# A change to a kernel

A Trainium2 kernel in Tile for eight cores. Each change is traced through the code before it is run; then its result is given, and at the end why.

## The inputs

From the reference program:

~~~python
D_MODEL = 2048
BATCH = 1
SEQ = 512
DEPTH = 2
N_MIXERS = 2
N_FOX_LAYERS = (DEPTH + 1) // 2
N_RET_LAYERS = DEPTH // 2
FOX_HEAD_DIM = 128
FOX_HEADS = D_MODEL // FOX_HEAD_DIM
FOX_WIDTH = FOX_HEADS * FOX_HEAD_DIM
FOX_BLOCK = 128
FOX_IN_COLS = 4 * FOX_WIDTH + FOX_HEADS
RET_QK_DIM = 256
RET_HEADS = D_MODEL // RET_QK_DIM
RET_V_DIM = 2 * RET_QK_DIM
RET_QK_WIDTH = RET_HEADS * RET_QK_DIM
RET_V_WIDTH = RET_HEADS * RET_V_DIM
RET_CHUNK = 128
RET_IN_COLS = 2 * RET_QK_WIDTH + 2 * RET_V_WIDTH
ROPE_BASE = 10000.0
LN_EPS = 1e-5
GN_EPS = 1e-6
QK_EPS = 1e-6
DEEPNORM_ALPHA = (2.0 * DEPTH) ** 0.25
DEEPNORM_BETA = (8.0 * DEPTH) ** -0.25
kernel_name = "fox_retnet_interleaved_deepnorm"
_drawn_inputs = setup_float32
def setup_float32(seed: int = 0) -> dict:
    key = jax.random.key(0)
    ks = jax.random.split(key, 10)
    std_in = D_MODEL ** -0.5
    fox_col_scale = jnp.ones((FOX_IN_COLS,), jnp.float32).at[2 * FOX_WIDTH:3 * FOX_WIDTH].set(DEEPNORM_BETA)
    ret_col_scale = jnp.ones((RET_IN_COLS,), jnp.float32).at[
        2 * RET_QK_WIDTH:2 * RET_QK_WIDTH + RET_V_WIDTH].set(DEEPNORM_BETA)
    x = jax.random.normal(ks[0], (BATCH, SEQ, D_MODEL), jnp.float32)
    fox_w_in = jax.random.normal(ks[1], (N_FOX_LAYERS, D_MODEL, FOX_IN_COLS), jnp.float32) * std_in * fox_col_scale
    fox_b_f = 3.0 + 0.5 * jax.random.normal(ks[2], (N_FOX_LAYERS, FOX_HEADS), jnp.float32)
    fox_q_gain = 1.0 + 0.02 * jax.random.normal(ks[3], (N_FOX_LAYERS, FOX_HEAD_DIM), jnp.float32)
    fox_k_gain = 1.0 + 0.02 * jax.random.normal(ks[4], (N_FOX_LAYERS, FOX_HEAD_DIM), jnp.float32)
    fox_w_out = (jax.random.normal(ks[5], (N_FOX_LAYERS, FOX_WIDTH, D_MODEL), jnp.float32)
                 * (FOX_WIDTH ** -0.5) * DEEPNORM_BETA)
    ret_w_in = jax.random.normal(ks[6], (N_RET_LAYERS, D_MODEL, RET_IN_COLS), jnp.float32) * std_in * ret_col_scale
    ret_w_out = (jax.random.normal(ks[7], (N_RET_LAYERS, RET_V_WIDTH, D_MODEL), jnp.float32)
                 * (RET_V_WIDTH ** -0.5) * DEEPNORM_BETA)
    ln_gain = 1.0 + 0.02 * jax.random.normal(ks[8], (DEPTH, D_MODEL), jnp.float32)
    ln_bias = 0.02 * jax.random.normal(ks[9], (DEPTH, D_MODEL), jnp.float32)
    return {"x": x, "fox_w_in": fox_w_in, "fox_b_f": fox_b_f, "fox_q_gain": fox_q_gain,
            "fox_k_gain": fox_k_gain, "fox_w_out": fox_w_out, "ret_w_in": ret_w_in,
            "ret_w_out": ret_w_out, "ln_gain": ln_gain, "ln_bias": ln_bias}
def setup_float32(seed=0):
    import zlib
    import numpy as np
    out = dict(_drawn_inputs(seed))
    spreads = {}
    factors = {'fox_b_f': 55.256, 'fox_q_gain': 31.324, 'fox_k_gain': 87.062}
    for name, (base, spread) in spreads.items():
        noise = np.random.default_rng([zlib.crc32(name.encode()), seed]).standard_normal(out[name].shape)
        drawn = base * np.exp(spread * noise) if base else spread * noise
        out[name] = __import__('jax').numpy.asarray(drawn.astype(out[name].dtype))
    for name, factor in factors.items():
        out[name] = (out[name] * factor).astype(out[name].dtype)
    return out
def setup_inputs():
    return {k: jnp.asarray(v).astype(jnp.bfloat16) for k, v in setup_float32(0).items()}
~~~

## The kernel

This version passes the check below. Parts that the changes do not touch are left out, as marked.

~~~python
from contextlib import ExitStack
import ml_dtypes
import numpy as np
import concourse.bass as bass
from concourse import mybir
F = mybir.ActivationFunctionType
A = mybir.AluOpType
X = mybir.AxisListType.X
BF = mybir.dt.bfloat16
F32 = mybir.dt.float32
FR = mybir.dt.float32r
ALPHA = 4.0 ** 0.25
AXES = ("core_a", "core_b", "hbm")
def input_shard_spec():
    return {
        "x": (None, None, AXES),
        "fox_w_out": (None, None, AXES),
        "ret_w_out": (None, AXES, None),
    }
def _tables():
    p = np.arange(128)
    ident = np.eye(128)
# ... lines 23 to 28 left out
    hsel[[1, 33], 128:256] = 1.0
    packed = np.concatenate([mask, selj, hsel], axis=1).astype(ml_dtypes.bfloat16)
    blk = (p[:, None] % 16 == p[None, :] % 16).astype(np.float32) / 2048
    f32pack = np.concatenate([ident.astype(np.float32), blk], axis=1)
    inv = 10000.0 ** (-np.arange(0, 256, 2, dtype=np.float64) / 256)
    ang = (np.arange(512, dtype=np.float32)[None, :] * inv.astype(np.float32)[:, None]).astype(np.float64)
    cs = np.stack([np.cos(ang), np.sin(ang)], axis=1).astype(np.float32)
    lg = np.log1p(-np.exp2(-5.0 - np.arange(8)))
    d = np.arange(512)[None, :] - p[:, None]
    dec = np.where(d >= 0, np.exp(np.maximum(d, 0)[None] * lg[:, None, None]), 0.0) / 16.0
    return ident.astype(ml_dtypes.bfloat16), packed, f32pack, cs, dec.reshape(8 * 128, 512).astype(np.float32)
class Later:
    def __init__(self):
        self.q = []
    def add(self, ns, fn):
        self.q.append([ns, fn])
    def tick(self, ns):
        for e in self.q:
            e[0] -= ns
        due = [e for e in self.q if e[0] <= 0]
        self.q = [e for e in self.q if e[0] > 0]
        for e in due:
            e[1]()
    def flush(self):
        self.tick(1e9)
later = Later()
def _weave(main, side):
    for need in side:
        while need > 0:
            got = next(main, None)
            if got is None:
                break
            later.tick(got)
            need -= got
    return main
def _mix(main, side):
    for need in side:
        yield 500
        while need > 0:
            got = next(main, None)
            if got is None:
                break
            need -= got
            yield got
    yield from main
def _drain(gen):
    for got in gen:
        later.tick(got)
def kernel(tc, ins, outs):
    E = mybir.EngineType
    later.q.clear()
    with tc.manual_schedule(engines={E.PE, E.Activation, E.DVE}):
        _kernel(tc, ins, outs)
def _kernel(tc, ins, outs):
    nc = tc.nc
    PE, ACT, DVE, POOL, SP = nc.tensor, nc.scalar, nc.vector, nc.gpsimd, nc.sync
# ... lines 85 to 91 left out
    SYNC = mybir.DependencyInfo(mybir.DependencyClass.Sync, mybir.DependencyReason.DATA)
    loads = []
    def load(dst, src, depth=2):
        i = SP.dma_start(out=dst, in_=src)
        if len(loads) >= depth:
            tc.add_manual_dep(i.ins, loads[-depth].ins.name, SYNC, reason="paced loads")
        loads.append(i)
        return i
    GROUPS = [list(range(8))]
    with ExitStack() as es:
        cp = es.enter_context(tc.sbuf_pool(name="const", bufs=1))
        wp = es.enter_context(tc.sbuf_pool(name="work", bufs=2))
# ... lines 104 to 111 left out
        def acc(shape=(128, 512), dt=F32):
            return pacc.tile(list(shape), dt, name="acc")
        def sc(shape=(128, 512), dt=F32):
            return psc.tile(list(shape), dt, name="sc")
        def tr(shape=(128, 512), dt=BF):
            return ptr.tile(list(shape), dt, name="tr")
        def sm(shape=(128, 512), dt=F32):
            return psm.tile(list(shape), dt, name="sm")
        def flat(t):
            return t[:].rearrange("p a b -> p (a b)")
        wf = fwp.tile([128, 16, 4, 256], BF, name="wf")
        xT = [fp.tile([128, 8, 2, 256], BF, name=f"xT{b}") for b in range(2)]
        yT = [fp.tile([128, 8, 2, 256], BF, name=f"yT{b}") for b in range(2)]
        x4 = fp.tile([128, 4, 256], BF, name="x4")
        xv = ins["x"][0].rearrange("(k p) c -> p k c", p=128)
        identt = cp.tile([128, 128], BF, name="ident")
        ident = identt[:]
        SP.dma_start(out=x4[:, 0:2, :], in_=xv[:, 0:2, :])
        ACT.dma_start(out=ident, in_=ident_d[:])
        ACT.preload_act_table_set("natural_log_exp_and_others")
        pid = SP.partition_id()
        wcol = bass.ds(pid * 256, 256)
        wi4 = ins["fox_w_in"][0][:, 0:8192].rearrange("(k p) (g c) -> k p g c", p=128, g=4)
        KS = list(range(0, 16, 2)) + list(range(1, 16, 2))
        wff = fp.tile([128, 16, 2], BF, name="wff")
        wfl = {}
        def load_wf(ns, depth=5):
            for n in ns:
                kk = KS[n]
                wfl[kk] = load(wf[:, kk, :, :], wi4[kk][:, :, wcol], depth=depth)
        load_wf(range(4))
        SP.dma_start(out=x4[:, 2:4, :], in_=xv[:, 2:4, :])
        dum = wp.tile([128, 512], BF, name="dum", tag="dum", bufs=1)
        DVE.memset(dum[:], 0.0)
        pk = cp.tile([128, 512], BF, name="pk")
        cmask, selj, hselb = pk[:, 0:128], pk[0:8, 128:256], pk[0:34, 256:512]
        fpk = cp.tile([128, 256], F32, name="fpk")
        identf, blkf = fpk[:, 0:128], fpk[:, 128:256]
        gqb = cp.tile([128, 2], BF, name="gqb")
        gqk = cp.tile([128, 1], F32, name="gqk")
        bfl = cp.tile([2, 1], BF, name="bfl")
        bff = cp.tile([2, 1], F32, name="bff")
        lgb = cp.tile([128, 2, 2], BF, name="lgb")
        lg = cp.tile([128, 2, 2], F32, name="lg")
        hsel = cp.tile([34, 256], FR, name="hsel")
        identr = cp.tile([128, 128], FR, name="identr")
        def load_small():
            apid = ACT.partition_id()
            i = ACT.dma_start(out=pk[:], in_=packed_d[:])
            tc.add_manual_dep(i.ins, wfl[KS[7]].ins.name, SYNC, reason="paced loads")
            ACT.dma_start(out=fpk[:], in_=f32_d[:])
            for i, nm in enumerate(("fox_q_gain", "fox_k_gain")):
                ACT.dma_start(out=gqb[:, i:i + 1], in_=ins[nm][0].rearrange("(p o) -> p o", o=1))
            ACT.dma_start(out=bfl[:], in_=ins["fox_b_f"].rearrange("o h -> h o")[bass.ds(apid * 2, 2), :])
            for i, nm in enumerate(("ln_gain", "ln_bias")):
                ACT.dma_start(out=lgb[:, i, :], in_=ins[nm][0, bass.ds(apid * 256, 256)].rearrange("(t p) -> p t", p=128))
        def prep_small():
            DVE.tensor_copy(bff[:], bfl[:])
            DVE.tensor_copy(hsel[:], hselb)
            DVE.tensor_copy(identr[:], ident)
            DVE.scalar_tensor_tensor(gqk[:], gqb[:, 0:1], 128.0 ** -0.5, gqb[:, 1:2], A.mult, A.mult)
            DVE.tensor_scalar(gqk[:], gqk[:], 128.0, None, A.mult)
            DVE.tensor_copy(lg[:], lgb[:])
        def const_col(v, name):
            t = cp.tile([128, 1], F32, name=name)
            DVE.memset(t[:], v)
            return t
        c_rms = const_col(128.0 * 1e-6, "c_rms")
        c_ln = const_col(1e-5, "c_ln")
        c_gn = const_col(1e-6, "c_gn")
        ones = cp.tile([128, 128], F32, name="ones")
        DVE.memset(ones[:], 1.0)
        onesr = cp.tile([128, 128], FR, name="onesr")
        DVE.tensor_copy(onesr[:], ones[:])
        wo = cp.tile([128, 16, 256], BF, name="wo")
        wr = cp.tile([128, 16, 2, 256], BF, name="wr")
        wv = cp.tile([128, 16, 512], BF, name="wv")
        cst = cp.tile([128, 2, 512], F32, name="cst")
        dec = cp.tile([128, 512], F32, name="dec")
        g2 = cp.tile([128, 2, 256], F32, name="g2")
        g2l = cp.tile([8, 2, 256], BF, name="g2l")
# ... lines 193 to 195 left out
        def load_rest():
            for k in range(0, 16, 4):
                load(wo[:, k:k + 4, :], wov[:, k:k + 4, :])
            load(cst[:], cs_d[:])
            for g in range(2):
                for k in range(0, 16, 4):
                    load(wr[:, k:k + 4, g, :], rw[:, k:k + 4, g * 2048:(g + 1) * 2048][:, :, wcol])
            for k in range(0, 16, 2):
                load(wv[:, k:k + 2, :], rw[:, k:k + 2, 4096:8192][:, :, vcol])
            load(dec[:], dec_d[bass.ds(pid * 128, 128), :])
            for i, nm in enumerate(("ln_gain", "ln_bias")):
                load(g2l[:, i, :], ins[nm][1].rearrange("(j f) -> j f", j=8))
        hT = [cp.tile([128, 8, 2, 256], BF, name=f"hT{b}") for b in range(2)]
        st = [cp.tile([128, 8, 4], F32, name=f"st{b}") for b in range(2)]
        hr = [cp.tile([128, 256], BF, name=f"hr{q}") for q in range(4)]
        class Exchange:
            def __init__(self, cc):
                self.cc, self.it = cc, iter(cc.sems)
            def __call__(self, dst, src, after=None, **kw):
                s = next(self.it)
                inc = self.cc.remote_dma_broadcast_einops(dst, src, remote_sem=s, **kw)
                if after is not None:
                    tc.add_manual_dep(self.cc.last_trigger.ins, after.ins.name, SYNC, reason="send order")
                self.cc.wait_inc(s, inc, acquire=[dst])
        def chain(*gens):
            for g in gens:
                yield from g
        xo = [fp.tile([128, 2, 256], BF, name=f"xo{b}") for b in range(2)]
        qT = [fp.tile([128, 2, 256], FR, name=f"qT{b}") for b in range(2)]
        kT = [fp.tile([128, 2, 256], FR, name=f"kT{b}") for b in range(2)]
        sg = [fp.tile([128, 2, 256], BF, name=f"sg{b}") for b in range(2)]
        vf = [fp.tile([128, 2, 256], BF, name=f"vf{b}") for b in range(2)]
        cb = [fp.tile([2, 256], F32, name=f"cb{b}") for b in range(2)]
        ch = [fp.tile([34, 256], FR, name=f"ch{b}") for b in range(2)]
        hown = [cp.tile([128, 2, 256], BF, name=f"ho{b}") for b in range(2)]
        rq = [cp.tile([128, 2, 256], BF, name="rq0")]
        rk = [cp.tile([128, 2, 256], BF, name="rk0")]
        rv = [cp.tile([128, 2, 512], BF, name="rv0")]
        rg = [cp.tile([128, 4, 256], BF, name="rg0")]
        for b in range(2):
            DVE.tensor_copy(ch[b][:], dum[0:34, 0:256])
        def silu1(src):
            hc = wp.tile([128, 512], F32, name="hc", tag="fa")
            DVE.tensor_scalar(hc[:], src, -40.0, None, A.max)
            return hc
        def silu2(dst, hc):
            e = wp.tile([128, 512], F32, name="sgm", tag="fb")
            ACT.activation(e[:], hc[:], F.Exp, scale=-1.0)
            ACT.activation(e[:], e[:], F.Ln, bias=1.0)
            ACT.activation(e[:], e[:], F.Exp, scale=-1.0)
            later.add(1600, lambda: DVE.tensor_tensor(dst, hc[:], e[:], A.mult))
        def silu(dst, src):
            silu2(dst, silu1(src))
        def x_in(b, xchg, after=None):
            t = tr([128, 2, 256])
            for kt in range(2):
                for r in range(2):
                    PE.transpose(t[:, kt, r * 128:(r + 1) * 128], x4[:, 2 * b + r, kt * 128:(kt + 1) * 128], ident)
                if b == 0:
                    DVE.tensor_copy(xo[b][:, kt, :], t[:, kt, :])
                    xchg(xT[b][:, :, kt, :], xo[b][:, kt, :], repeat="R p f -> S p R f")
            if b == 1:
                DVE.tensor_copy(xo[b][:], t[:])
                xchg(xT[b][:], xo[b][:], after=after, repeat="R p k f -> S p R k f")
        def xk(b, kk):
            return xT[b][:, kk // 2, kk % 2, :]
        pf = [None, None]
        def fox_f(b):
            p = sm([128, 2, 2])
            for r in range(2):
                for n, kk in enumerate(KS):
                    PE.matmul(p[:, r, :], xk(b, kk)[:, r * 128:(r + 1) * 128], wff[:, kk, :],
                              start=n == 0, stop=n == 15)
            fs = wp.tile([128, 2, 2], F32, name="fs")
            DVE.tensor_copy(fs[:], p[:])
            pf[b] = fs
        def fox_gate_cum(b):
            pt = sm([2, 256])
            for r in range(2):
                PE.matmul(pt[:, r * 128:(r + 1) * 128], pf[b][:, r, :], identf, start=True, stop=True)
            zb = wp.tile([2, 256], F32, name="zb", bufs=1)
            DVE.tensor_scalar(zb[:], pt[:], bff[:], None, A.add)
            az = wp.tile([2, 256], F32, name="az", bufs=1)
            ACT.activation(az[:], zb[:], F.Abs)
            ACT.activation(az[:], az[:], F.Exp, scale=-1.0)
            ACT.activation(az[:], az[:], F.Ln, bias=1.0)
            later.add(900, lambda: fox_cum(b, zb, az))
        def fox_cum(b, zb, az):
            lf = wp.tile([2, 256], F32, name="lf", bufs=1)
            DVE.scalar_tensor_tensor(lf[:], zb[:], 0.0, az[:], A.min, A.subtract)
            DVE.tensor_tensor_scan(cb[b][:], ones[0:2, 0:1].to_broadcast([2, 256]), lf[:],
                                   0.0 if b == 0 else cb[0][:, 255:256], A.mult, A.add)
            DVE.tensor_scalar(ch[b][0:2, :], cb[b][:], -1.0, None, A.mult)
            DVE.scalar_tensor_tensor(ch[b][32:34, :], cb[b][:], -1.0, ch[b][0:2, :].bitcast(F32), A.mult, A.subtract)
        def fox_norm1(a):
            sq = wp.tile([128, 512], FR, name="sq", tag="fc")
            ACT.activation(sq[:], flat(a), F.Square)
            return sq
        def fox_norm2(a, sq, dst, gain):
            ss = sc()
            PE.matmul(ss[:], onesr[:], sq[:], start=True, stop=True)
            rs = wp.tile([128, 512], F32, name="rs", tag="fd")
            ACT.activation(rs[:], ss[:], F.Ln, bias=c_rms[:])
            ACT.activation(rs[:], rs[:], F.Exp, scale=-0.5)
            def mul():
                if gain is not None:
                    DVE.scalar_tensor_tensor(flat(dst), flat(a), gain[:], rs[:], A.mult, A.mult)
                else:
                    DVE.tensor_tensor(flat(dst), flat(a), rs[:], A.mult)
            later.add(1200, mul)
        def fox_projA():
            accs = [acc([128, 2, 256]) for _ in range(4)]
            for n, kk in enumerate(KS):
                s, e = n == 0, n == 15
                for g in (0, 1, 3):
                    for h in range(2):
                        PE.matmul(accs[g][:, h, :], wf[:, kk, g, h * 128:(h + 1) * 128], xk(0, kk),
                                  start=s and h == 0, stop=e and h == 1, skip_group_check=True)
                for r in range(2):
                    PE.matmul(accs[2][:, r, :], xk(0, kk)[:, r * 128:(r + 1) * 128], wf[:, kk, 2, :],
                              start=s and r == 0, stop=e and r == 1, skip_group_check=True)
                if n == 9:
                    x_in(1, c1x, after=wfl[KS[12]])
            return accs
        def fox_sideA(accs):
            sk = fox_norm1(accs[1])
            sq = fox_norm1(accs[0])
            hc = silu1(flat(accs[3]))
            fox_f(0)
            fox_gate_cum(0)
            yield 500
            fox_norm2(accs[1], sk, kT[0], None)
            fox_norm2(accs[0], sq, qT[0], gqk)
            ACT.activation(flat(vf[0]), flat(accs[2]), F.Copy)
            yield 3300
            later.flush()
            yield from fox_attn(0, lambda: silu2(flat(sg[0]), hc))
            yield 2500
            yield from fox_out(0)
        def fox_projB():
            b = 1
            for g in (1, 0):
                a = acc([128, 2, 256])
                for n, kk in enumerate(KS):
                    for h in range(2):
                        PE.matmul(a[:, h, :], wf[:, kk, g, h * 128:(h + 1) * 128], xk(b, kk),
                                  start=n == 0 and h == 0, stop=n == 15 and h == 1, skip_group_check=True)
                    yield 262
                sq = fox_norm1(a)
                if g == 1:
                    fox_f(b)
                    ka, ks = a, sq
                    yield 900
                else:
                    fox_norm2(ka, ks, kT[b], None)
                    fox_gate_cum(b)
                    qa, qs = a, sq
            a = acc([128, 2, 256])
            for r in range(2):
                for n, kk in enumerate(KS):
                    PE.matmul(a[:, r, :], xk(b, kk)[:, r * 128:(r + 1) * 128], wf[:, kk, 2, :],
                              start=n == 0, stop=n == 15)
                    yield 131
                if r == 0:
                    fox_norm2(qa, qs, qT[b], gqk)
            ACT.activation(flat(vf[b]), flat(a), F.Copy)
        def fox_gateB():
            b = 1
            a = acc([128, 2, 256])
            for h in range(2):
                for n, kk in enumerate(KS):
                    PE.matmul(a[:, h, :], wf[:, kk, 3, h * 128:(h + 1) * 128], xk(b, kk),
                              start=n == 0, stop=n == 15)
                    yield 131
            silu(flat(sg[b]), flat(a))
        def fox_attn(b, mid=None):
            yo = fp.tile([128, 2, 256], BF, name=f"yo{b}")
            prs, pts = {}, {}
            def S(qi, h):
                nk = (2 * b + qi + 1) * 128
                s = sc()
                lq = qT[b][:, h, qi * 128:(qi + 1) * 128]
                hs = hsel[:, h * 128:(h + 1) * 128]
                parts = [(bb, 256 * bb, min(256, nk - 256 * bb)) for bb in range(b + 1)]
                for bb, o, n in parts:
                    PE.matmul(s[:, o:o + n], lq, kT[bb][:, h, 0:n], start=bb == 0, stop=False, skip_group_check=True)
                for bb, o, n in parts:
                    PE.matmul(s[:, o:o + n], hs, ch[bb][:, 0:n], start=False, stop=False, skip_group_check=True)
                PE.matmul(s[:, nk - 128:nk], ident, cmask, start=False, stop=True, skip_group_check=True)
                nm = wp.tile([128, 1], F32, name="nm")
                DVE.tensor_reduce(nm[:], s[:, 0:nk], X, A.max, negate=True)
                pr = wp.tile([128, 512], BF, name="pr")
                su = wp.tile([128, 1], F32, name="su")
                ACT.activation(pr[:, 0:nk], s[:, 0:nk], F.Exp, bias=nm[:], accum_out=su[:])
                prs[qi, h] = pr, su
            def T(qi, h):
                nk = (2 * b + qi + 1) * 128
                pr, su = prs[qi, h]
                rc = wp.tile([128, 1], F32, name="rc")
                DVE.reciprocal(rc[:], su[:])
                DVE.tensor_scalar(pr[:, 0:nk], pr[:, 0:nk], rc[:], None, A.mult)
                t = tr()
                for kb in range(nk // 128):
                    PE.transpose(t[:, kb * 128:(kb + 1) * 128], pr[:, kb * 128:(kb + 1) * 128], ident)
                pt = wp.tile([128, 512], BF, name="pt")
                DVE.tensor_copy(pt[:, 0:nk], t[:, 0:nk])
                pts[qi, h] = pt
            def V(h):
                later.flush()
                po = sm([128, 2, 128])
                for qi in range(2):
                    nk = 2 * b + qi + 1
                    for kb in range(nk):
                        PE.matmul(po[:, qi, :], vf[kb // 2][:, kb % 2, h * 128:(h + 1) * 128],
                                  pts[qi, h][:, kb * 128:(kb + 1) * 128], start=kb == 0, stop=kb == nk - 1)
                DVE.tensor_tensor(yo[:, h, :], po[:].rearrange("p a b -> p (a b)"), sg[b][:, h, :], A.mult)
                c1x(yT[b][:, :, h, :], yo[:, h, :], repeat="R p f -> S p R f")
            later.flush()
            S(0, 0)
            yield 300
            S(1, 0)
            yield 900
            T(0, 0)
            S(0, 1)
            yield 500
            T(1, 0)
            S(1, 1)
            if mid is not None:
                mid()
# ... lines 425 to 432 left out
        def fox_out(b):
            a = acc([128, 2, 256])
            z = wp.tile([128, 2, 256], FR, name="z", bufs=1)
            zq = wp.tile([128, 2, 256], FR, name="zq", tag="fc")
            for half in range(2):
                for ct in range(2):
                    for r in range(8):
                        kk = 2 * r + half
                        PE.matmul(a[:, ct, :], wo[:, kk, ct * 128:(ct + 1) * 128], yT[b][:, r, half, :],
                                  start=half == 0 and ct == 0 and r == 0, stop=half == 1 and r == 7,
                                  skip_group_check=True)
                    if half == 1:
                        DVE.scalar_tensor_tensor(z[:, ct, :], xo[b][:, ct, :], ALPHA, a[:, ct, :], A.mult, A.add)
                        ACT.activation(zq[:, ct, :], z[:, ct, :].bitcast(F32), F.Square)
            yield 1000
            ps = sm([128, 4, 2])
            for r in range(2):
                for i, t in enumerate((z, zq)):
                    for ct in range(2):
                        PE.matmul(ps[:, r * 2 + i, :], t[:, ct, r * 128:(r + 1) * 128], onesr[:, 0:2],
                                  start=ct == 0, stop=ct == 1, skip_group_check=True)
            so = wp.tile([128, 4], F32, name="so")
            DVE.tensor_copy(so[:], ps[:, :, 0])
            c1x(st[b][:], so[:], repeat="R p f -> S p R f")
            yield 2200
            s1 = wp.tile([128, 4], F32, name="s1")
            DVE.tensor_reduce(s1[:], st[b][:].rearrange("p r s -> p s r"), X, A.add)
            mr = wp.tile([128, 2, 2], F32, name="mr")
            s1v = s1[:].rearrange("p (r s) -> p r s", s=2)
            DVE.tensor_scalar(mr[:, 0, :], s1v[:, :, 0], -1.0 / 2048, None, A.mult)
            m2 = wp.tile([128, 2], F32, name="m2")
            DVE.tensor_tensor(m2[:], mr[:, 0, :], mr[:, 0, :], A.mult)
            DVE.scalar_tensor_tensor(m2[:], s1v[:, :, 1], 1.0 / 2048, m2[:], A.mult, A.subtract)
            ACT.activation(m2[:], m2[:], F.Ln, bias=c_ln[:])
            ACT.activation(mr[:, 1, :], m2[:], F.Exp, scale=-0.5)
            ms = []
            for i in range(2):
                for r in range(2):
                    m = wp.tile([128, 128], FR, name="mb", bufs=4)
                    DVE.tensor_scalar(m[:], ones[:], mr[:, i, r:r + 1], None, A.mult)
                    ms.append(m)
            yield 1200
            pb = sc([128, 2, 256])
            for i in range(2):
                for r in range(2):
                    PE.matmul(pb[:, i, r * 128:(r + 1) * 128], ms[2 * i + r][:], identr[:], start=True, stop=True)
            for ct in range(2):
                t1 = wp.tile([128, 256], F32, name="t1")
                DVE.tensor_tensor(t1[:], z[:, ct, :].bitcast(F32), pb[:, 0, :], A.add)
                DVE.scalar_tensor_tensor(t1[:], t1[:], lg[:, 0, ct:ct + 1], pb[:, 1, :], A.mult, A.mult)
                ACT.activation(hown[b][:, ct, :], t1[:], F.Identity, bias=lg[:, 1, ct:ct + 1])
                c1x(hT[b][:, :, ct, :], hown[b][:, ct, :], repeat="R p f -> S p R f")
        def residual(b):
            for r in range(2):
                t = tr([128, 256])
                for ct in range(2):
                    PE.transpose(t[:, ct * 128:(ct + 1) * 128], hown[b][:, ct, r * 128:(r + 1) * 128], ident)
                rs = wp.tile([128, 256], BF, name="rsd", bufs=4)
                DVE.tensor_scalar(rs[:], t[:], ALPHA, None, A.mult)
                c1x(hr[2 * b + r][:], rs[:], rearrange="R (S a) f -> S (R a) f")
        def hk(b, kk):
            return hT[b][:, kk // 2, kk % 2, :]
        def ret_qk(b):
            cs = cst[:, :, b * 256:(b + 1) * 256]
            for g, dst in ((0, rq[b]), (1, rk[b])):
# ... lines 498 to 503 left out
                ca = wp.tile([128, 2, 256], F32, name="ca", tag="fa")
                sa = wp.tile([128, 2, 256], F32, name="sa", tag="fb")
# ... lines 506 to 509 left out
        def ret_v(b):
            for r in range(2):
# ... lines 512 to 515 left out
                vs = wp.tile([128, 1], F32, name="vs")
                vt = wp.tile([128, 512], F32, name="vt", tag="fd")
                ACT.activation(vt[:], a[:], F.Copy, accum_out=vs[:])
                def centre(r=r, vs=vs, vt=vt):
                    DVE.tensor_scalar(vs[:], vs[:], -1.0 / 512, None, A.mult)
                    DVE.tensor_scalar(rv[b][:, r, :], vt[:], vs[:], None, A.add)
                later.add(600, centre)
        def ret_gate(b):
            for jj in range(2):
                a = acc([128, 2, 256])
                for i in range(2):
                    j = 2 * jj + i
                    for n, kk in enumerate(KS):
                        PE.matmul(a[:, i, :], wg[:, kk, j * 128:(j + 1) * 128], hk(b, kk), start=n == 0, stop=n == 15)
                        yield 131
                silu(rg[b][:, 2 * jj:2 * jj + 2, :].rearrange("p a b -> p (a b)"), flat(a))
        warm = sm()
        def keep_warm(n):
            for _ in range(n):
                PE.matmul(warm[:], dum[:, 0:128], dum[:], start=True, stop=True)
        keep_warm(4)
        shared = [t[:] for t in xT + yT + hT + st + hr]
        with tc.collective(replica_groups=GROUPS, shared_outs=shared, sems=17) as c1:
            c1x = Exchange(c1)
            x_in(0, c1x)
            keep_warm(8)
            load_wf(range(4, 5))
            tc.add_manual_dep(loads[-1].ins, c1.last_trigger.ins.name, SYNC, reason="load after send")
            load_wf(range(5, 10))
            load_small()
            load_wf(range(10, 16))
            load(wff[:], ins["fox_w_in"][0].rearrange("(k p) c -> p k c", p=128)[:, :, 8192:8208][:, :, bass.ds(pid * 2, 2)])
            load_rest()
            accs = fox_projA()
            prep_small()
            main = chain(fox_projB(), _mix(fox_gateB(), chain([3000], fox_attn(1))))
            _drain(_weave(main, fox_sideA(accs)))
            wctx.__exit__(None, None, None)
            rwp = es.enter_context(tc.sbuf_pool(name="retw", bufs=1, side="right", reuse_waits="tile"))
            wg = rwp.tile([128, 16, 512], BF, name="wg")
            w2 = rwp.tile([128, 4, 2048], BF, name="w2")
            for k in range(0, 16, 2):
                load(wg[:, k:k + 2, :], rw[:, k:k + 2, 8192:12288][:, :, vcol])
                if k == 0:
                    tc.add_manual_dep(loads[-1].ins, c1.last_trigger.ins.name, SYNC, reason="load after send")
            w2v = ins["ret_w_out"][0].rearrange("(j p) c -> p j c", p=128)
            for j in range(4):
                load(w2[:, j, :], w2v[:, j, :])
            def sideB():
                yield 4500
                yield from fox_out(1)
                yield 6000
                residual(0)
                yield 3000
                residual(1)
            _drain(_weave(chain(ret_qk(0), ret_v(0), ret_gate(0)), sideB()))
        fctx.__exit__(None, None, None)
        rp = es.enter_context(tc.sbuf_pool(name="ret", bufs=1, reuse_waits="tile"))
        rec = [rp.tile([128, 8, 256], BF, name=f"rec{q}") for q in range(4)]
        fin = [rp.tile([128, 2048], BF, name=f"fin{q}") for q in range(4)]
        rq.append(rp.tile([128, 2, 256], BF, name="rq1"))
        rk.append(rp.tile([128, 2, 256], BF, name="rk1"))
        rv.append(rp.tile([128, 2, 512], BF, name="rv1"))
        rg.append(rp.tile([128, 4, 256], BF, name="rg1"))
        def ret_scores(b, ss):
            for kb in range(2 * b + 2):
                q0 = max(0, kb * 128 - b * 256)
                s = sc([128, 256])
                for i in range(2):
                    PE.matmul(s[:, q0:256], rk[kb // 2][:, i, (kb % 2) * 128:(kb % 2 + 1) * 128],
                              rq[b][:, i, q0:256], start=i == 0, stop=i == 1)
                d0 = b * 256 + q0 - kb * 128
                sb = wp.tile([128, 256], BF, name="sb", bufs=4)
                DVE.tensor_tensor(sb[:, q0:256], s[:, q0:256], dec[:, d0:d0 + 256 - q0], A.mult)
                ss.append((sb, q0))
                yield 500
        def ret_pv(b, ss, res):
            later.flush()
            yr = rp.tile([128, 4, 256], BF, name="yr", bufs=2)
            sqs = []
            for jj in range(2):
# ... lines 597 to 603 left out
                sq = wp.tile([128, 2, 256], FR, name="rsq", tag="fc")
# ... lines 605 to 613 left out
            rstd = wp.tile([128, 2], F32, name="rstd")
# ... lines 615 to 617 left out
        def ret_out(b, r, res):
            q = 2 * b + r
            yr, rstd = res
            pt = rp.tile([128, 2048], BF, name="part", bufs=2)
# ... lines 622 to 637 left out
        def ret_ln(q):
            s2 = wp.tile([128, 2], F32, name="s2")
            zz = wp.tile([128, 256], F32, name="zz")
            jk = wp.tile([128, 256], F32, name="jk")
# ... lines 642 to 650 left out
            mv = wp.tile([128, 2], F32, name="mv")
            DVE.tensor_copy(mv[:], p2[:])
            m2 = wp.tile([128, 1], F32, name="m22")
# ... lines 654 to 657 left out
            fo = wp.tile([128, 256], BF, name="fo")
# ... lines 659 to 669 left out
            def side0():
                yield 1000
                ss = []
                yield from ret_scores(0, ss)
                yield 800
                yield from ret_pv(0, ss, r0)
# ... lines 676 to 691 left out
~~~

## The check

Each version is built for the chip and then run in the instruction-level simulator with its race detector on. The run must end, and the outputs must be finite and agree with the reference within bounds. A version can fail by a data race, a semaphore race, a deadlock, NaN or inf, wrong values, a read of memory that it has not written, or a refusal by the build. The simulator fills memory that was never written with NaN and refuses most reads of bytes that still belong to an earlier tile. Tile gives a tile its slot at its first write; tiles of one tag take their slots in the order in which the code first writes them, while other ready work may be reordered; a deadlock over slots is found when the kernel is built. The race detector takes semaphore waits and drains, with what follows from them, as order. Queue order serves between TensorE's matmuls and transposes, except in the row-tile case below; on another engine it does not order a compute instruction's write after an earlier compute instruction's read, whatever the distance. It also counts as data races, when nothing orders them, two engines on one PSUM bank and 32-partition quadrant, reads included; two matmuls from different row tiles of one tiling mode into one bank and quadrant; and two Pool instructions in which different Q7 cores both read or both write the same 16 partitions, the cores being counted from each operand's start partition. A wait on an engine's compute instruction covers its earlier compute instructions. Most reads of SBUF or PSUM bytes last written under another tensor's name are refused, padding included.

## Change 1, to the kernel above

~~~diff
--- before.py
+++ after.py
@@ -29,7 +29,7 @@
     hsel[[1, 33], 128:256] = 1.0
     packed = np.concatenate([mask, selj, hsel], axis=1).astype(ml_dtypes.bfloat16)
     blk = (p[:, None] % 16 == p[None, :] % 16).astype(np.float32) / 2048
-    f32pack = np.concatenate([ident.astype(np.float32), blk], axis=1)
+    f32pack = np.concatenate([np.triu(np.ones((128, 128))), np.ones((128, 128)), blk], axis=1).astype(np.float32)
     inv = 10000.0 ** (-np.arange(0, 256, 2, dtype=np.float64) / 256)
     ang = (np.arange(512, dtype=np.float32)[None, :] * inv.astype(np.float32)[:, None]).astype(np.float64)
     cs = np.stack([np.cos(ang), np.sin(ang)], axis=1).astype(np.float32)
@@ -91,7 +91,7 @@
     dec_d = nc.inline_tensor(dec_np, name="decay_tab")
     SYNC = mybir.DependencyInfo(mybir.DependencyClass.Sync, mybir.DependencyReason.DATA)
     loads = []
-    def load(dst, src, depth=2):
+    def load(dst, src, depth=3):
         i = SP.dma_start(out=dst, in_=src)
         if len(loads) >= depth:
             tc.add_manual_dep(i.ins, loads[-depth].ins.name, SYNC, reason="paced loads")
@@ -126,7 +126,7 @@
         xv = ins["x"][0].rearrange("(k p) c -> p k c", p=128)
         identt = cp.tile([128, 128], BF, name="ident")
         ident = identt[:]
-        SP.dma_start(out=x4[:, 0:2, :], in_=xv[:, 0:2, :])
+        ACT.dma_start(out=x4[:, 0:2, :], in_=xv[:, 0:2, :])
         ACT.dma_start(out=ident, in_=ident_d[:])
         ACT.preload_act_table_set("natural_log_exp_and_others")
         pid = SP.partition_id()
@@ -145,12 +145,13 @@
         DVE.memset(dum[:], 0.0)
         pk = cp.tile([128, 512], BF, name="pk")
         cmask, selj, hselb = pk[:, 0:128], pk[0:8, 128:256], pk[0:34, 256:512]
-        fpk = cp.tile([128, 256], F32, name="fpk")
-        identf, blkf = fpk[:, 0:128], fpk[:, 128:256]
+        fpk = cp.tile([128, 384], F32, name="fpk")
+        tri, blkf = fpk[:, 0:256], fpk[:, 256:384]
+        ones = fpk[:, 128:256]
         gqb = cp.tile([128, 2], BF, name="gqb")
         gqk = cp.tile([128, 1], F32, name="gqk")
-        bfl = cp.tile([2, 1], BF, name="bfl")
-        bff = cp.tile([2, 1], F32, name="bff")
+        bfl = cp.tile([128, 2], BF, name="bfl")
+        bff = cp.tile([128, 2, 2], F32, name="bff")
         lgb = cp.tile([128, 2, 2], BF, name="lgb")
         lg = cp.tile([128, 2, 2], F32, name="lg")
         hsel = cp.tile([34, 256], FR, name="hsel")
@@ -162,13 +163,15 @@
             ACT.dma_start(out=fpk[:], in_=f32_d[:])
             for i, nm in enumerate(("fox_q_gain", "fox_k_gain")):
                 ACT.dma_start(out=gqb[:, i:i + 1], in_=ins[nm][0].rearrange("(p o) -> p o", o=1))
-            ACT.dma_start(out=bfl[:], in_=ins["fox_b_f"].rearrange("o h -> h o")[bass.ds(apid * 2, 2), :])
+            ACT.dma_start(out=bfl[:], in_=ins["fox_b_f"][0:1, bass.ds(apid * 2, 2)].to_broadcast([128, 2]))
             for i, nm in enumerate(("ln_gain", "ln_bias")):
                 ACT.dma_start(out=lgb[:, i, :], in_=ins[nm][0, bass.ds(apid * 256, 256)].rearrange("(t p) -> p t", p=128))
         def prep_small():
-            DVE.tensor_copy(bff[:], bfl[:])
+            for r in range(2):
+                DVE.tensor_copy(bff[:, r, :], bfl[:])
             DVE.tensor_copy(hsel[:], hselb)
             DVE.tensor_copy(identr[:], ident)
+            DVE.tensor_copy(onesr[:], ones)
             DVE.scalar_tensor_tensor(gqk[:], gqb[:, 0:1], 128.0 ** -0.5, gqb[:, 1:2], A.mult, A.mult)
             DVE.tensor_scalar(gqk[:], gqk[:], 128.0, None, A.mult)
             DVE.tensor_copy(lg[:], lgb[:])
@@ -179,10 +182,7 @@
         c_rms = const_col(128.0 * 1e-6, "c_rms")
         c_ln = const_col(1e-5, "c_ln")
         c_gn = const_col(1e-6, "c_gn")
-        ones = cp.tile([128, 128], F32, name="ones")
-        DVE.memset(ones[:], 1.0)
         onesr = cp.tile([128, 128], FR, name="onesr")
-        DVE.tensor_copy(onesr[:], ones[:])
         wo = cp.tile([128, 16, 256], BF, name="wo")
         wr = cp.tile([128, 16, 2, 256], BF, name="wr")
         wv = cp.tile([128, 16, 512], BF, name="wv")
@@ -238,6 +238,15 @@
             hc = wp.tile([128, 512], F32, name="hc", tag="fa")
             DVE.tensor_scalar(hc[:], src, -40.0, None, A.max)
             return hc
+        def silu_steps(dst, hc):
+            e = wp.tile([128, 512], F32, name="sgm", tag="fb")
+            ACT.activation(e[:], hc[:], F.Exp, scale=-1.0)
+            yield
+            ACT.activation(e[:], e[:], F.Ln, bias=1.0)
+            yield
+            ACT.activation(e[:], e[:], F.Exp, scale=-1.0)
+            yield
+            DVE.tensor_tensor(dst, hc[:], e[:], A.mult)
         def silu2(dst, hc):
             e = wp.tile([128, 512], F32, name="sgm", tag="fb")
             ACT.activation(e[:], hc[:], F.Exp, scale=-1.0)
@@ -247,62 +256,64 @@
         def silu(dst, src):
             silu2(dst, silu1(src))
         def x_in(b, xchg, after=None):
+            if b == 0:
+                for kt, t in enumerate((tr([128, 256]), sm([128, 256], BF))):
+                    for r in range(2):
+                        PE.transpose(t[:, r * 128:(r + 1) * 128], x4[:, r, kt * 128:(kt + 1) * 128], ident)
+                    DVE.tensor_copy(xo[b][:, kt, :], t[:])
+                    xchg(xT[b][:, :, kt, :], xo[b][:, kt, :], repeat="R p f -> S p R f")
+                return
             t = tr([128, 2, 256])
             for kt in range(2):
                 for r in range(2):
                     PE.transpose(t[:, kt, r * 128:(r + 1) * 128], x4[:, 2 * b + r, kt * 128:(kt + 1) * 128], ident)
-                if b == 0:
-                    DVE.tensor_copy(xo[b][:, kt, :], t[:, kt, :])
-                    xchg(xT[b][:, :, kt, :], xo[b][:, kt, :], repeat="R p f -> S p R f")
-            if b == 1:
-                DVE.tensor_copy(xo[b][:], t[:])
-                xchg(xT[b][:], xo[b][:], after=after, repeat="R p k f -> S p R k f")
+            DVE.tensor_copy(xo[b][:], t[:])
+            xchg(xT[b][:], xo[b][:], after=after, repeat="R p k f -> S p R k f")
         def xk(b, kk):
             return xT[b][:, kk // 2, kk % 2, :]
         pf = [None, None]
-        def fox_f(b):
-            p = sm([128, 2, 2])
+        def fox_f_step(b, p, n, kk):
             for r in range(2):
-                for n, kk in enumerate(KS):
-                    PE.matmul(p[:, r, :], xk(b, kk)[:, r * 128:(r + 1) * 128], wff[:, kk, :],
-                              start=n == 0, stop=n == 15)
-            fs = wp.tile([128, 2, 2], F32, name="fs")
-            DVE.tensor_copy(fs[:], p[:])
-            pf[b] = fs
-        def fox_gate_cum(b):
+                PE.matmul(p[:, r, :], xk(b, kk)[:, r * 128:(r + 1) * 128], wff[:, kk, :],
+                          start=n == 0 and r == 0, stop=n == 15, skip_group_check=True)
+        def fox_logf(b, p):
+            zb = wp.tile([128, 2, 2], F32, name="zb", bufs=1)
+            DVE.tensor_tensor(zb[:], p[:], bff[:], A.add)
+            az = wp.tile([128, 2, 2], F32, name="az", bufs=1)
+            DVE.scalar_tensor_tensor(az[:], zb[:], -1.0, zb[:], A.mult, A.min)
+            ACT.activation(az[:], az[:], F.Exp)
+            ACT.activation(az[:], az[:], F.Ln, bias=1.0)
+            lf = wp.tile([128, 2, 2], F32, name="lf")
+            DVE.scalar_tensor_tensor(lf[:], zb[:], 0.0, az[:], A.min, A.subtract)
+            return lf
+        def fox_cum(b, lf):
             pt = sm([2, 256])
-            for r in range(2):
-                PE.matmul(pt[:, r * 128:(r + 1) * 128], pf[b][:, r, :], identf, start=True, stop=True)
-            zb = wp.tile([2, 256], F32, name="zb", bufs=1)
-            DVE.tensor_scalar(zb[:], pt[:], bff[:], None, A.add)
-            az = wp.tile([2, 256], F32, name="az", bufs=1)
-            ACT.activation(az[:], zb[:], F.Abs)
-            ACT.activation(az[:], az[:], F.Exp, scale=-1.0)
-            ACT.activation(az[:], az[:], F.Ln, bias=1.0)
-            later.add(900, lambda: fox_cum(b, zb, az))
-        def fox_cum(b, zb, az):
-            lf = wp.tile([2, 256], F32, name="lf", bufs=1)
-            DVE.scalar_tensor_tensor(lf[:], zb[:], 0.0, az[:], A.min, A.subtract)
-            DVE.tensor_tensor_scan(cb[b][:], ones[0:2, 0:1].to_broadcast([2, 256]), lf[:],
-                                   0.0 if b == 0 else cb[0][:, 255:256], A.mult, A.add)
+            PE.matmul(pt[:], lf[:, 0, :], tri, start=True, stop=False, skip_group_check=True)
+            PE.matmul(pt[:, 128:256], lf[:, 1, :], tri[:, 0:128], start=False, stop=True, skip_group_check=True)
+            prev = 0.0 if b == 0 else cb[0][:, 255:256]
+            DVE.tensor_scalar(cb[b][:], pt[:], prev, None, A.add)
             DVE.tensor_scalar(ch[b][0:2, :], cb[b][:], -1.0, None, A.mult)
             DVE.scalar_tensor_tensor(ch[b][32:34, :], cb[b][:], -1.0, ch[b][0:2, :].bitcast(F32), A.mult, A.subtract)
         def fox_norm1(a):
             sq = wp.tile([128, 512], FR, name="sq", tag="fc")
             ACT.activation(sq[:], flat(a), F.Square)
             return sq
-        def fox_norm2(a, sq, dst, gain):
+        def fox_ss(sq):
             ss = sc()
             PE.matmul(ss[:], onesr[:], sq[:], start=True, stop=True)
             rs = wp.tile([128, 512], F32, name="rs", tag="fd")
-            ACT.activation(rs[:], ss[:], F.Ln, bias=c_rms[:])
-            ACT.activation(rs[:], rs[:], F.Exp, scale=-0.5)
+            return ss, rs
+        def fox_norm2(a, ssrs, dst, gain, h, delay=600):
+            ss, rs = ssrs
+            cols = slice(h * 256, (h + 1) * 256)
+            ACT.activation(rs[:, cols], ss[:, cols], F.Ln, bias=c_rms[:])
+            ACT.activation(rs[:, cols], rs[:, cols], F.Exp, scale=-0.5)
             def mul():
                 if gain is not None:
-                    DVE.scalar_tensor_tensor(flat(dst), flat(a), gain[:], rs[:], A.mult, A.mult)
+                    DVE.scalar_tensor_tensor(dst[:, h, :], a[:, h, :], gain[:], rs[:, cols], A.mult, A.mult)
                 else:
-                    DVE.tensor_tensor(flat(dst), flat(a), rs[:], A.mult)
-            later.add(1200, mul)
+                    DVE.tensor_tensor(dst[:, h, :], a[:, h, :], rs[:, cols], A.mult)
+            later.add(delay, mul)
         def fox_projA():
             accs = [acc([128, 2, 256]) for _ in range(4)]
             for n, kk in enumerate(KS):
@@ -314,50 +325,65 @@
                 for r in range(2):
                     PE.matmul(accs[2][:, r, :], xk(0, kk)[:, r * 128:(r + 1) * 128], wf[:, kk, 2, :],
                               start=s and r == 0, stop=e and r == 1, skip_group_check=True)
-                if n == 9:
-                    x_in(1, c1x, after=wfl[KS[12]])
+                if n == 10:
+                    x_in(1, c1x, after=wfl[KS[14]])
             return accs
         def fox_sideA(accs):
             sk = fox_norm1(accs[1])
             sq = fox_norm1(accs[0])
             hc = silu1(flat(accs[3]))
-            fox_f(0)
-            fox_gate_cum(0)
+            pf = sm([128, 2, 2])
+            for n, kk in enumerate(KS):
+                fox_f_step(0, pf, n, kk)
+            lf = fox_logf(0, pf)
+            yield 300
+            sk = fox_ss(sk)
+            sq = fox_ss(sq)
             yield 500
-            fox_norm2(accs[1], sk, kT[0], None)
-            fox_norm2(accs[0], sq, qT[0], gqk)
+            fox_cum(0, lf)
+            for h in range(2):
+                fox_norm2(accs[1], sk, kT[0], None, h)
+                fox_norm2(accs[0], sq, qT[0], gqk, h)
+            yield 1500
+            later.flush()
             ACT.activation(flat(vf[0]), flat(accs[2]), F.Copy)
-            yield 3300
-            later.flush()
-            yield from fox_attn(0, lambda: silu2(flat(sg[0]), hc))
+            sgm = silu_steps(flat(sg[0]), hc)
+            yield from fox_attn(0, lambda: next(sgm, None))
             yield 2500
             yield from fox_out(0)
+        bnorm = []
         def fox_projB():
             b = 1
-            for g in (1, 0):
-                a = acc([128, 2, 256])
-                for n, kk in enumerate(KS):
+            pf = sm([128, 2, 2])
+            ka = acc([128, 2, 256])
+            for n, kk in enumerate(KS):
+                for h in range(2):
+                    PE.matmul(ka[:, h, :], wf[:, kk, 1, h * 128:(h + 1) * 128], xk(b, kk),
+                              start=n == 0 and h == 0, stop=n == 15 and h == 1, skip_group_check=True)
+                fox_f_step(b, pf, n, kk)
+                yield 312
+            ksq = fox_norm1(ka)
+            lf = fox_logf(b, pf)
+            qa = acc([128, 2, 256])
+            for n, kk in enumerate(KS):
+                for h in range(2):
+                    PE.matmul(qa[:, h, :], wf[:, kk, 0, h * 128:(h + 1) * 128], xk(b, kk),
+                              start=n == 0 and h == 0, stop=n == 15 and h == 1, skip_group_check=True)
+                yield 262
+                if n == 5:
+                    fox_cum(b, lf)
+                    ss = fox_ss(ksq)
                     for h in range(2):
-                        PE.matmul(a[:, h, :], wf[:, kk, g, h * 128:(h + 1) * 128], xk(b, kk),
-                                  start=n == 0 and h == 0, stop=n == 15 and h == 1, skip_group_check=True)
-                    yield 262
-                sq = fox_norm1(a)
-                if g == 1:
-                    fox_f(b)
-                    ka, ks = a, sq
-                    yield 900
-                else:
-                    fox_norm2(ka, ks, kT[b], None)
-                    fox_gate_cum(b)
-                    qa, qs = a, sq
+                        fox_norm2(ka, ss, kT[b], None, h)
+            bnorm.append((qa, fox_norm1(qa)))
+        def fox_vB():
+            b = 1
             a = acc([128, 2, 256])
             for r in range(2):
                 for n, kk in enumerate(KS):
                     PE.matmul(a[:, r, :], xk(b, kk)[:, r * 128:(r + 1) * 128], wf[:, kk, 2, :],
                               start=n == 0, stop=n == 15)
                     yield 131
-                if r == 0:
-                    fox_norm2(qa, qs, qT[b], gqk)
             ACT.activation(flat(vf[b]), flat(a), F.Copy)
         def fox_gateB():
             b = 1
@@ -368,7 +394,7 @@
                               start=n == 0, stop=n == 15)
                     yield 131
             silu(flat(sg[b]), flat(a))
-        def fox_attn(b, mid=None):
+        def fox_attn(b, mid=lambda: None):
             yo = fp.tile([128, 2, 256], BF, name=f"yo{b}")
             prs, pts = {}, {}
             def S(qi, h):
@@ -412,16 +438,18 @@
                 c1x(yT[b][:, :, h, :], yo[:, h, :], repeat="R p f -> S p R f")
             later.flush()
             S(0, 0)
+            mid()
             yield 300
             S(1, 0)
-            yield 900
+            mid()
+            yield 700
             T(0, 0)
             S(0, 1)
+            mid()
             yield 500
             T(1, 0)
             S(1, 1)
-            if mid is not None:
-                mid()
+            mid()
             yield 800
             V(0)
             yield 300
@@ -431,18 +459,17 @@
             yield 800
             V(1)
         def fox_out(b):
-            a = acc([128, 2, 256])
+            aa = [acc([128, 256]) for _ in range(2)]
             z = wp.tile([128, 2, 256], FR, name="z", bufs=1)
             zq = wp.tile([128, 2, 256], FR, name="zq", tag="fc")
             for half in range(2):
                 for ct in range(2):
                     for r in range(8):
                         kk = 2 * r + half
-                        PE.matmul(a[:, ct, :], wo[:, kk, ct * 128:(ct + 1) * 128], yT[b][:, r, half, :],
-                                  start=half == 0 and ct == 0 and r == 0, stop=half == 1 and r == 7,
-                                  skip_group_check=True)
+                        PE.matmul(aa[ct][:], wo[:, kk, ct * 128:(ct + 1) * 128], yT[b][:, r, half, :],
+                                  start=half == 0 and r == 0, stop=half == 1 and r == 7)
                     if half == 1:
-                        DVE.scalar_tensor_tensor(z[:, ct, :], xo[b][:, ct, :], ALPHA, a[:, ct, :], A.mult, A.add)
+                        DVE.scalar_tensor_tensor(z[:, ct, :], xo[b][:, ct, :], ALPHA, aa[ct][:], A.mult, A.add)
                         ACT.activation(zq[:, ct, :], z[:, ct, :].bitcast(F32), F.Square)
             yield 1000
             ps = sm([128, 4, 2])
@@ -469,7 +496,7 @@
             for i in range(2):
                 for r in range(2):
                     m = wp.tile([128, 128], FR, name="mb", bufs=4)
-                    DVE.tensor_scalar(m[:], ones[:], mr[:, i, r:r + 1], None, A.mult)
+                    DVE.tensor_scalar(m[:], ones, mr[:, i, r:r + 1], None, A.mult)
                     ms.append(m)
             yield 1200
             pb = sc([128, 2, 256])
@@ -529,6 +556,14 @@
                         PE.matmul(a[:, i, :], wg[:, kk, j * 128:(j + 1) * 128], hk(b, kk), start=n == 0, stop=n == 15)
                         yield 131
                 silu(rg[b][:, 2 * jj:2 * jj + 2, :].rearrange("p a b -> p (a b)"), flat(a))
+        def fox_attnB():
+            yield 700
+            qa, qsq = bnorm[0]
+            ss = fox_ss(qsq)
+            for h in range(2):
+                fox_norm2(qa, ss, qT[1], gqk, h)
+            yield 1600
+            yield from fox_attn(1)
         warm = sm()
         def keep_warm(n):
             for _ in range(n):
@@ -539,16 +574,14 @@
             c1x = Exchange(c1)
             x_in(0, c1x)
             keep_warm(8)
-            load_wf(range(4, 5))
-            tc.add_manual_dep(loads[-1].ins, c1.last_trigger.ins.name, SYNC, reason="load after send")
-            load_wf(range(5, 10))
+            load_wf(range(4, 10))
             load_small()
             load_wf(range(10, 16))
             load(wff[:], ins["fox_w_in"][0].rearrange("(k p) c -> p k c", p=128)[:, :, 8192:8208][:, :, bass.ds(pid * 2, 2)])
             load_rest()
             accs = fox_projA()
             prep_small()
-            main = chain(fox_projB(), _mix(fox_gateB(), chain([3000], fox_attn(1))))
+            main = chain(fox_projB(), _mix(chain(fox_vB(), fox_gateB()), fox_attnB()))
             _drain(_weave(main, fox_sideA(accs)))
             wctx.__exit__(None, None, None)
             rwp = es.enter_context(tc.sbuf_pool(name="retw", bufs=1, side="right", reuse_waits="tile"))
@@ -556,8 +589,6 @@
             w2 = rwp.tile([128, 4, 2048], BF, name="w2")
             for k in range(0, 16, 2):
                 load(wg[:, k:k + 2, :], rw[:, k:k + 2, 8192:12288][:, :, vcol])
-                if k == 0:
-                    tc.add_manual_dep(loads[-1].ins, c1.last_trigger.ins.name, SYNC, reason="load after send")
             w2v = ins["ret_w_out"][0].rearrange("(j p) c -> p j c", p=128)
             for j in range(4):
                 load(w2[:, j, :], w2v[:, j, :])
~~~

### Trace

1. The diff in order.
 - `f32pack` grows to [triu | ones | blk], 128 × 384 fp32.
 - `load` depth goes 2 to 3; the first `x4` load moves from SP to ACT.
 - `fpk` becomes 384 wide; `tri`, `ones`, `blkf` are views of it, and `identf` goes.
 - `bfl`/`bff` become [128, 2] and [128, 2, 2], loaded by a broadcast. `onesr` is filled in `prep_small`.
 - `silu_steps` is added. `x_in(0)` uses one `tr` tile and one `sm` tile.
 - `fox_f_step`, `fox_logf` and a matmul `fox_cum` replace the scan. `fox_norm2` is split by half, with `fox_ss` apart.
 - `fox_projA`'s `x_in(1)` moves to n == 10. `fox_sideA`, `fox_projB`, `fox_vB` and `fox_attnB` are reordered.
 - `mid` is called four times. `fox_out` takes two `acc` tiles. Two "load after send" edges are removed.

2. `ones` and `onesr`. `fpk` is written by `ACT.dma_start(out=fpk[:]...)` in `load_small`, and `DVE.tensor_copy(onesr[:], ones)` is in `prep_small`, traced after `fox_projA`. First read of `onesr` is `fox_ss` in `fox_sideA`, later still. `ones` in `fox_out` reads the same DMA bytes under the name `fpk`. The writer precedes each printed reader.

3. `fox_cum` values. `pt` [2, 256]: the first matmul with `tri` gives, for column c < 128, the sum of `lf[p, 0]` over p ≤ c, and for c ≥ 128 the whole block's total. The second adds the running sum of `lf[:, 1, :]` to columns 128 to 255, whose bits the first has set, so it accumulates. `prev` is `cb[0][:, 255:256]`, [2, 1]. This equals the old scan.

4. `fox_f_step` bits. At n = 0, r = 0 `start` clears the bank; r = 1 has start False and lands on clear bits, so it overwrites. At n = 7 both columns accumulate, at n = 15 both stop. The Trainium skill's PSUM page allows one `first_mm` per bank with disjoint columns. `az` = min(-z, z) = -|z|, so `Exp` and `Ln` with bias 1 give log(1+e^-|z|) as before.

5. Semaphores. Is 17 still the count of exchanges? `x_in(0)` 2, `x_in(1)` 1, `yT` 4, `st` 2, `hT` 4, `hr` 4: 17, matching `sems=17`.

6. `silu_steps`: three ACT steps, then the DVE product on the fourth `next`. `mid()` runs four times, after each `S`, so `sg[0]` is written before `V(0)`.

7. Slots of `sm`. The pool sizes are in unprinted lines, so the demand is counted instead. `keep_warm(4)` first writes `warm = sm()`. Then `x_in(0)` transposes into `sm([128, 256], BF)`. Then `keep_warm(8)` writes `warm` again. PE is under `tc.manual_schedule`, so its instructions are taken in code order. The x tile's first write comes while `warm` still has a later accessor: two `sm` slots are needed. Before the change, `x_in` used only `tr`, so one sufficed there.

8. Same tag in the weave. `fox_sideA` yields 300; `fox_projB` writes `pf` at n = 0 and yields 312. The side issues two `fox_ss` and yields 500; main runs n = 1 and n = 2 (624). Then `fox_cum(0, lf)` first writes `pt = sm([2, 256])`. `pf` of block 1 still has matmuls n = 3 to 15 behind it on PE and a DVE read after those. Again two live `sm` tiles. With one slot, `pt` waits for the release of `pf`, whose later matmuls stand behind `pt` on PE.

9. Tag `sc`. `sk = fox_ss(sk)` and `sq = fox_ss(sq)` write two `sc` tiles. The loop then puts on ACT: Ln k half 0, Ln q half 0, Ln k half 1, Ln q half 1. With one slot, q's matmul waits for the release of k's tile, which needs Ln k half 1, which stands behind Ln q half 0, which needs q's matmul. So two `sc` slots are needed. The old `fox_norm2` finished Ln for k before issuing q, so one could do.

10. Tag `acc`. `accs = [acc([128, 2, 256]) for _ in range(4)]`, all four written at n = 0 and all still accumulating at n = 15: four slots, each 2 × 256 × 4 = 2,048 bytes, a full bank. `tr` is written by `x_in` and by `T`, so it needs at least one.

11. Can all fit? 4 `acc` + 2 `sc` + 2 `sm` + 1 `tr` = 9 banks. PSUM has 8 banks of 2 KiB per partition, by the Trainium skill's PSUM page, and each tile is padded to a bank. The old order needed at least 4 + 1 + 1 + 1 = 7 on the printed lines, so it left one spare. The pool lines are unchanged and must fit 8, so either `sm` or `sc` (if not a larger need elsewhere) has one slot. Either choice closes one of the cycles of steps 7 to 9. The escape would be PE or ACT being reordered despite the manual schedule, or two of these names sharing slots in the unseen lines; nothing printed shows that.

12. Remaining places. `fox_out(0)` with two `acc` tiles: beside `qa` and `fox_vB`'s tile that makes four, and `vf`'s copy releases one before `fox_gateB` writes. `fc` holds `qsq` and `zq`, two of two. The removed load edges were pacing; the loads keep tile dependencies and depth edges. `x4` is split over two queues with disjoint rows. No further fault appears.

13. Weighing. Values, semaphores and first reads close. The bank count does not: the new code needs two `sm` and two `sc` tiles at once beside four `acc` and one `tr`. The most likely first meeting is `x_in(0)`'s `sm` tile against `warm`, a slot cycle that the build would find. The forecast is a deadlock, with some doubt because the pool lines are unseen.

Verdict before the run: it deadlocks (chance of passing: 27 in 100).

### Result

The version deadlocked.

~~~text
concourse.bass_interp.DeadlockException: Deadlock detected!
Tile sm_203 (needed by I-209, InstMatmult from kernel.py::262) is waiting for a slot of tag 'sm' (without tag= or offset=, a tile's tag is its name) of pool 'sm' (bufs=1); all of that tag's slots are held by sm_194.
If the tiles on a line above must be live at the same time, raise bufs= for their tag or give some of them another tag.
Core 0, ins I-210, InstMatmult from kernel.py::262 deadlocked waiting for instruction I-209, InstMatmult from kernel.py::262 to start in instruction I-210
Core 0, ins I-211, InstTensorCopy from kernel.py::263 deadlocked waiting for instruction I-210, InstMatmult from kernel.py::262 to complete in instruction I-211
Core 0, ins I-211, InstTensorCopy from kernel.py::263 deadlocked waiting for instruction I-209, InstMatmult from kernel.py::262 to complete in instruction I-211
Core 0, ins I-212, InstRemoteDMABroadcastHostgenTriggerAnt from kernel.py::216 deadlocked waiting for instruction I-211, InstTensorCopy from kernel.py::263 to complete in instruction I-212
Core 0, ins I-213, InstRemoteWaitInc from kernel.py::219 deadlocked waiting for instruction I-212, InstRemoteDMABroadcastHostgenTriggerAnt from kernel.py::216 to complete in instruction I-213
Core 0, ins I-214, InstMatmult from kernel.py::570 deadlocked waiting for instruction I-210, InstMatmult from kernel.py::262 to start in instruction I-214
Core 0, ins I-215, InstMatmult from kernel.py::570 deadlocked waiting for instruction I-214, InstMatmult from kernel.py::570 to start in instruction I-215
Core 0, ins I-216, InstMatmult from kernel.py::570 deadlocked waiting for instruction I-215, InstMatmult from kernel.py::570 to start in instruction I-216
Core 0, ins I-218, InstMatmult from kernel.py::570 deadlocked waiting fo
~~~

## Trying a fix

Steps 7 and 8 found it: `sm_194` is `warm`, `sm_203` is the second tile of `x_in(0)`, and pool `sm` has `bufs=1`. I-209 (line 262) waits while I-214 (line 570) stands behind I-210. Both collisions, this one and `pt` against block 1's `pf`, need another pool.

~~~diff
--- before.py
+++ after.py
@@ -258,5 +258,5 @@
         def x_in(b, xchg, after=None):
             if b == 0:
-                for kt, t in enumerate((tr([128, 256]), sm([128, 256], BF))):
+                for kt, t in enumerate((tr([128, 256]), sc([128, 256], BF))):
                     for r in range(2):
                         PE.transpose(t[:, r * 128:(r + 1) * 128], x4[:, r, kt * 128:(kt + 1) * 128], ident)
@@ -288,5 +288,5 @@
             return lf
         def fox_cum(b, lf):
-            pt = sm([2, 256])
+            pt = tr([2, 256], F32)
             PE.matmul(pt[:], lf[:, 0, :], tri, start=True, stop=False, skip_group_check=True)
             PE.matmul(pt[:, 128:256], lf[:, 1, :], tri[:, 0:128], start=False, stop=True, skip_group_check=True)
~~~

The `sc` pool is idle during `x_in(0)`. `tr` tiles are written and copied out without a yield between, so `pt` fits one slot. Block 1's `pf` is read before `V(0)` asks for `sm`: the yields before it draw 17 main steps, and the 17th follows `fox_logf`. The main risk is step 9: `sc` likely has two slots, but its pool line is left out. A race behind the deadlock is the smaller risk. Chance of passing: 77 in 100.

The patched version read memory that it had not written, or went out of bounds.

~~~text
concourse.bass_interp.WorkerFailure: Worker process crashed during simulation: 1 (exit code 1), 2 (exit code 1), 3 (exit code 1), 4 (exit code 1), 5 (exit code 1), 6 (exit code 1), 7 (exit code 1), 8 (exit code 1)
Worker 1 raised RuntimeError: Attempt to read data for sbuf tensor sg1_179 (id: 51) accessed memory that's uninitialized
(The other workers' errors are in this exception's `raised`, and on stderr.)
~~~

### A second try, on top of the first

The run shows the slot deadlock gone; an ordering fault that it hid now shows. Worker 1 reads `sg1_179`, which is `sg[1]`, unwritten. Its reader is `V(0)` of `fox_attn(1)`; its writer is `silu` at the end of `fox_gateB`. `_mix` runs pieces of 131 against the side's yields. Those before `V(0)`, 700, 1600, 300, 700, 500 and 800, draw 6 + 13 + 3 + 6 + 4 + 7 = 39 pieces. `chain(fox_vB(), fox_gateB())` has 64, and `silu` runs on the 65th call, so the read is traced before the write. The change put `fox_vB` into this mix and dropped the wait of 3000. At least 26 more calls must come before `V(0)`; its `later.flush()` then issues the product. The wait goes after block 1's `fox_norm2`, so `qa` is still released early.

~~~diff
--- before.py
+++ after.py
@@ -563,5 +563,5 @@
             for h in range(2):
                 fox_norm2(qa, ss, qT[1], gqk, h)
-            yield 1600
+            yield 5600
             yield from fox_attn(1)
         warm = sm()
~~~

A wait of 5600 draws 43 pieces, so 69 calls come before `V(0)` against the 65 needed; `vf[1]` is copied on the 33rd. Once the mixed generator is empty, the side simply goes on. No tile is held longer: `qa` and `qsq` are used before the wait, and `fox_attn(1)` overlaps the first block's attention less. What remains is a race or wrong values in parts that no run has yet reached. Chance of passing: 83 in 100.

The patched version passed the check.

The run bears out that the lengthened wait suffices for `sg[1]` and, with the first try's build, that the slots are granted; it was not made on a chip. The yields leave room for 69 calls, but only 65 are made: the 65th traces `silu`, finds the generator empty and ends the loop of the 800 yield. `qa` is not wholly used before the wait: its multiply is queued there with a delay of 600 and traced within the wait, as it was with 1600. Nor does the wait take overlap from the first block's attention, unless the three unprinted lines before its last `yield 800` hold a very long yield: its printed yields draw 23 main steps before `V(1)`, and `fox_projB` alone has 32. The wait cures the missing write, since `silu` is now traced before `V(0)` and Tile can order the two. It gives up part of the overlap of `fox_attn(1)` with `fox_vB` and `fox_gateB`; nothing but the sums of the yields keeps the order. Neither `sc` for the x tile nor `tr` for `pt` was tested alone.

## Why change 1 failed

Two rules decide. First, a tile asked for on PE while the tag's only slot still has an accessor further on in PE's fixed order can never be granted. The fixed order comes from `tc.manual_schedule`. The old `x_in` put both halves in one `tr` tile, so nothing else asked for `sm` between the two warm-up calls, and the old `fox_f` wrote and copied its `sm` tile without a yield.

Second, Tile orders a read after a write only if the write is traced first. In `_mix` that rests on the sums of the yields: nothing ties `V(0)` of block 1 to `silu` of `fox_gateB`. Before the change the gate's 32 pieces stood alone in the mix, and the yields 3000, 300, 900, 500 and 800 drew more than that ahead of `V(0)`, so `sg[1]` was registered in time.

On a chip. The build stops while the instructions are being ordered, so no program exists and nothing reaches a chip.

The trace in hindsight. The forecast of a deadlock was right, and step 7 decided it. Its open doubt, the unseen pool size, is settled by `bufs=1`; step 11 got there by bank arithmetic, without knowing which of `sm` and `sc` was single. Step 8's second cycle was never reported alone: its trips hold (300 - 312 < 0, then 500 - 624 < 0), and the patched version removes it by moving `pt` to `tr`. Step 9's need for two `sc` slots is untouched by the patches, so on its argument the version's passing means that `sc` has at least two. Step 12 closed with no further fault, yet did not count the pieces of `chain(fox_vB(), fox_gateB())` against the yields of `fox_attnB`; step 6 checked the writer of `sg[0]` only. The deadlock hid that missing write of `sg[1]`.

To carry over. When a change takes a new tile from a PSUM tag, list the tiles of that tag that still have an access which stands behind the new tile's first write, either in an engine's fixed order or through waits over other engines as in step 9, long-lived ones such as `warm` included, and compare that count with the slots the banks can leave for the tag. When it moves work between woven generators, recount the yields so that each writer is traced before its reader.
